# A change to a kernel

A Trainium2 kernel in raw Bass. Each change is traced through the code before it is run; then its result is given, and at the end why.

## The inputs

From the reference program:

~~~python
D_MODEL = 1024
BATCH = 1
SEQ = 256
DEPTH = 2
GRID_W = 64
CTX_LEN = 256
EPS = 1e-6
N_MOD = 6
HEAD_DIM = 64
N_Q_HEADS = 8
N_KV_HEADS = 2
Q_PER_KV = N_Q_HEADS // N_KV_HEADS
WINDOW = 128
ATTN_BLOCK = 128
BAND = 3 * ATTN_BLOCK
ROPE_BASE = 10000.0
FNET_GROUPS = 4
FNET_GROUP_DIM = 128
FNET_WIDTH = FNET_GROUPS * FNET_GROUP_DIM
HYENA_WIDTH = 512
HYENA_ORDER = 2
SHORT_CONV = 3
FILTER_EMB = 33
FILTER_BANDS = (FILTER_EMB - 1) // 2
FILTER_HIDDEN = 64
DECAY_TARGET = 1e-2
FAST_DECAY_PCT = 0.3
SLOW_DECAY_PCT = 1.5
ATTN_WIDTH = N_Q_HEADS * HEAD_DIM
KV_WIDTH = N_KV_HEADS * HEAD_DIM
N_BRANCHES = 3
Q_OFF = 0
K_OFF = Q_OFF + ATTN_WIDTH
V_OFF = K_OFF + KV_WIDTH
F_OFF = V_OFF + KV_WIDTH
H_OFF = F_OFF + FNET_WIDTH
G_OFF = H_OFF + (HYENA_ORDER + 1) * HYENA_WIDTH
IN_WIDTH = G_OFF + N_BRANCHES * D_MODEL
N_EXPERTS = 16
N_GROUPS = 4
EXPERTS_PER_GROUP = N_EXPERTS // N_GROUPS
TOP_K = 2
EXPERT_FF = 1024
EXPERT_BLOCK = 128
~~~

The reference program's inputs, by name, type and shape:

~~~text
x: float32 [1, 256, 1024]
c: float32 [1, 1024]
ctx: float32 [1, 256, 1024]
c_ctx: float32 [1024]
w_mod: float32 [2, 1024, 6144]
b_mod: float32 [2, 6144]
norm_mix: float32 [2, 1024]
norm_ffn: float32 [2, 1024]
w_in: float32 [2, 1024, 5888]
attn_sink: float32 [2, 8]
conv_w: float32 [2, 3, 1536]
conv_b: float32 [2, 1536]
filt_w1: float32 [2, 33, 64]
filt_b1: float32 [2, 64]
filt_freq: float32 [2, 64]
filt_w2: float32 [2, 64, 64]
filt_b2: float32 [2, 64]
filt_w3: float32 [2, 64, 2048]
hyena_bias: float32 [2, 2, 512]
w_branch_attn: float32 [2, 512, 1024]
w_branch_fnet: float32 [2, 512, 1024]
w_branch_hyena: float32 [2, 512, 1024]
w_out: float32 [2, 1024, 1024]
w_router: float32 [1024, 16]
b_router: float32 [16]
w_exp_gate: float32 [2, 16, 1024, 1024]
w_exp_up: float32 [2, 16, 1024, 1024]
w_exp_down: float32 [2, 16, 1024, 1024]
norm_final: float32 [1024]
~~~

## The kernel

This version passes the check below. Parts that the changes do not touch are left out, as marked.

~~~python
from contextlib import ExitStack
import concourse.bass as bass
from concourse import mybir
F32 = mybir.dt.float32
F32R = mybir.dt.float32r
I32 = mybir.dt.int32
ALU = mybir.AluOpType
ACT = mybir.ActivationFunctionType
AX = mybir.AxisListType
P = 128
D = 1024
KB = D // P
SEQ = 256
DEPTH = 2
HD = 64
NH = 8
NKV = 2
NE = 16
EPS = 1e-6
HY = 512
CH = 512
SLOT = KB * CH
HALF = SLOT // 2
N_RAW, N_SPLIT = 6, 3
PER_EXPERT = 12
PER_LAYER = PER_EXPERT * NE
W_OFF = {"q": 0, "kv": 512, "f": 768, "v": 1280, "x1": 1792, "x2": 2304, "ga": 2816, "gf": 3840, "gh": 4864}
ROWS_PER_PART = 64
OVER_BLOCKS = [3, 1]
MAGIC = 12582912.0
TWO_PI = (6.28125, 0.0019350051879882812, 3.019915981956753e-07)
INV_2PI = 0.15915494309189535
PI = 3.1415925
C_ID, C_TRI, C_ONE = 0, 128, 256
C_DFT = 384
C_INV = C_DFT + 2 * 6 * P
C_ROPE = C_INV + 4 * SEQ
C_MASK = C_ROPE + 2 * 4 * HD
C_EXP = C_MASK + 2 * 512
C_END = C_EXP + 64
FR0, FR1, FI0, FI1, FIZ, FRN = range(6)
def tokens_of(l):
    return [0, 1, 2, 3] if l < DEPTH - 1 else [0, 1]
def plan_jobs(l):
    T = tokens_of(l)
    S = list(range(len(T) // 2))
    out = []
    def job(who, *name):
        out.append((name, who))
    for tb in range(4):
        for half in range(2):
# ... lines 52 to 97 left out
        for half in range(2):
# ... lines 99 to 103 left out
        for half in range(2):
# ... lines 105 to 109 left out
def filter_jobs(l, g):
    taps = [[("f3", l, o, d, tt) for d in range(2) for tt in range(2)] for o in range(2)]
    spec = [[("fk", l, o, b) for b in range(5)] for o in range(2)]
    return [[("fl", l, 1)], [("fl", l, 2)], taps[0], [("fn", l, 0)], spec[0] + taps[1], [("fn", l, 1)], spec[1]][g]
OPENING = []
# ... lines 115 to 119 left out
def hybrid_kernel(nc, A, out):
# ... lines 121 to 127 left out
    DONE = {n: i + 1 for i, n in enumerate(order)}
# ... lines 129 to 132 left out
    def w_in(l, name, n, cols):
        o = W_OFF[name] + n * CH
        return A["w_in"][l, :, o:o + cols].rearrange("(k p) n -> p k n", p=P)
# ... lines 136 to 164 left out
    with ctx:
        def sb(name, shape, dt=F32):
            return ctx.enter_context(nc.sbuf_tensor(name, shape, dt))
        def sem(name):
            return ctx.enter_context(nc.semaphore(name))
        bank = [ctx.enter_context(nc.psum_tensor(f"bank{i}", [P, 512], F32)) for i in range(8)]
        ring_at = -(-nc.sbuf_base // 32) * 32
        ring = sb("ring", [P, 6 * SLOT])
# ... lines 173 to 180 left out
        ident = const[:, C_ID:C_ID + P]
# ... lines 182 to 188 left out
        M = 3 * SLOT
        def lent(a, n):
            return ring[:, M + a:M + a + n]
# ... lines 192 to 221 left out
        PT = work[:, 2048:3072].rearrange("p (i k n) -> p i k n", i=2, k=4)
# ... lines 223 to 240 left out
        xs = mixed[:, 0:2048].rearrange("p (i n) -> p i n", i=2)
        silu = mixed[:, 4096:5120].rearrange("p (i n) -> p i n", i=2)
        hexp = mixed[:, 5120:6144].rearrange("p (i n) -> p i n", i=2)
        hT_flat = hT[:, :, :].rearrange("p k n -> p (k n)")
        ys = work[:, 2048:4096].rearrange("p (i n) -> p i n", i=2)
        over_xT = work[:, 0:1024].rearrange("p (k n) -> p k n", k=KB)
        over_hT = hT_flat[:, 0:1024].rearrange("p (k n) -> p k n", k=KB)
        def parts(name, shape, at):
            return nc.alloc_sbuf_tensor_at(name, shape, F32R, offset=at)
        w_hi = parts("w_hi", [P, N_SPLIT, 4, CH], ring_at + 4 * M)
        w_lo = parts("w_lo", [P, N_SPLIT, 4, CH], ring_at + 4 * (M + N_SPLIT * HALF))
        hexpT_hi = parts("hexpT_hi", [P, 2, KB, P], hT_at)
        hexpT_lo = parts("hexpT_lo", [P, 2, KB, P], hT_at + 4 * 2048)
        xsT_hi = parts("xsT_hi", [P, 2, KB, P], mixed_at + 4 * 2048)
        xsT_lo = parts("xsT_lo", [P, 2, KB, P], work_at)
# ... lines 256 to 277 left out
        spec_dram = nc.dram_tensor("spec_dram", (DEPTH, P, 2 * 5 * HY), F32, kind="Internal").ap()
        mod_dram = nc.dram_tensor("mod_dram", (DEPTH, 2, 6, D), F32, kind="Internal").ap()
        hp_dram = nc.dram_tensor("hp_dram", (DEPTH * 2, SEQ + 2, 3 * HY), F32, kind="Internal").ap()
        ys_dram = nc.dram_tensor("ys_dram", (P * NE, D), F32, kind="Internal").ap()
        ys_over = [nc.dram_tensor(f"ys_over{l}", (P * NE * OVER_BLOCKS[l], D), F32, kind="Internal").ap()
                   for l in range(DEPTH)]
        h2_of = [nc.dram_tensor(f"h2_dram{l}", (P * len(tokens_of(l)), D), F32, kind="Internal").ap() for l in range(DEPTH)]
        row_tok_of = [nc.dram_tensor(f"row_tok{l}", (P * ROWS_PER_PART, 1), I32, kind="Internal").ap()
                      for l in range(DEPTH)]
        slot_loaded = [sem(f"slot_loaded{i}") for i in range(6)]
# ... lines 288 to 331 left out
        xt_mm = sem("xt_mm")
        xt_hi = sem("xt_hi")
        xt_lo = sem("xt_lo")
        hi_done = sem("hi_done")
        lo_done = sem("lo_done")
        w_used = sem("w_used")
        silu_done = sem("silu_done")
        h_done = sem("h_done")
        ht_mm = sem("ht_mm")
        ht_hi = sem("ht_hi")
        ht_lo = sem("ht_lo")
        ys_took = sem("ys_took")
# ... lines 344 to 354 left out
        T_BEFORE = [0, 4]
        ROWS_AT = {(0, 0): 0, (0, 1): 4, (1, 0): 8, (1, 1): 12}
        N_SMALL = 16 * 11
        def expert_w(l, name, e, n, rows=slice(0, D)):
            w = A[name]
            if isinstance(e, int):
                return w[l, e, rows, n * CH:(n + 1) * CH].rearrange("(k p) n -> p k n", p=P)
            return w[l, bass.ds(e, 1), rows, n * CH:(n + 1) * CH].rearrange("o (k p) n -> p (o k) n", p=P)
        def slot(s, cols=CH):
            return ring[:, s * SLOT:s * SLOT + KB * cols].rearrange("p (k n) -> p k n", k=KB)
        def raw(i):
            return ring[:, i * HALF:(i + 1) * HALF].rearrange("p (k n) -> p k n", k=4)
        EXPERT_CHUNKS = (("w_exp_gate", 0), ("w_exp_up", 0), ("w_exp_gate", 1), ("w_exp_up", 1),
                         ("w_exp_down", 0), ("w_exp_down", 1))
        def ready_at(e, p):
            if isinstance(e, int):
                p = p - 8 if e == NE else p
                return (PER_EXPERT * e - 4 if e else 0) + p + 1
            return e * PER_EXPERT + (p - 3)
        def position(e, p):
            if isinstance(e, int) and e == 0:
                return p
            return (p + 2 - (8 if isinstance(e, int) and e == NE else 0)) % N_RAW
        def turns(e):
            return 8 if isinstance(e, int) and e == 0 else PER_EXPERT
        @block.sync
        def _(sp):
            sp.dma_start(const[:, :], A["k_const"]).then_inc(const_loaded, 16)
            owner = [None] * 3
            def wait_slot(s):
                if owner[s] is not None:
                    sp.wait_ge(owner[s][0], owner[s][1])
            def conv_loads(l, c):
                T = tokens_of(l)
                i = 3 * T_BEFORE[l] + c * len(T)
                for b in range(2):
                    sp.wait_ge(hp_stored[b], 16 * (i + len(T)) // 2)
                if c > 0:
                    sp.wait_ge(conv_done, i)
                sp.dma_start(conv_w[:, 0:3, :], A["conv_w"][l, :, c * HY:(c + 1) * HY].partition_broadcast(P))\
                    .then_inc(convw_loaded, 16)
                sp.dma_start(conv_w[:, 3, :], A["conv_b"][l, c * HY:(c + 1) * HY].partition_broadcast(P))\
                    .then_inc(convw_loaded, 16)
                for tb in T:
                    if i >= 2:
                        sp.wait_ge(conv_done, i - 1)
                    for j in range(3):
                        r = (tb % 2) * P + j
                        sp.dma_start(stage[:, i % 2, j, :], hp_dram[2 * l + tb // 2, r:r + P, c * HY:(c + 1) * HY])\
                            .then_inc(stage_loaded[i % 2], 16)
                    i += 1
            n = 0
            for l in range(DEPTH):
                until = layer_start[l + 1] if l + 1 < DEPTH else len(mix)
                while n < until:
# ... lines 410 to 414 left out
                    else:
                        dst = slot(s, src.shape[-1])
                    sp.dma_start(dst, src).then_inc(slot_loaded[2 * s], 16)
                    owner[s] = (mm_done, DONE[last])
                    n += 1
                    if key[0] == "in" and key[2] in ("kv", "q", "f"):
                        conv_loads(key[1], ("kv", "q", "f").index(key[2]))
                def load(e, p):
                    name, half = EXPERT_CHUNKS[p // 2]
                    i = position(e, p) % N_RAW
                    if isinstance(e, int) and e == 0 and p < N_RAW:
                        wait_slot(i // 2)
                    else:
                        sp.wait_ge(lo_done, ready_at(e, p) + (l * PER_LAYER - N_RAW))
                    rows = slice(p % 2 * 512, p % 2 * 512 + 512)
                    sp.dma_start(raw(i), expert_w(l, name, e if p < 8 else e - 1, half, rows)).then_inc(slot_loaded[i], 16)
                def turn(e):
                    for p in range(turns(e)):
                        load(e, p)
# ... lines 434 to 441 left out
                o = over[l]
                sp.wait_ge(idx_ready, 2 * l + 2)
                busiest = sp.value_load(most[0:1, 0:1], min_val=0, max_val=512)
                with sp.If(busiest > P):
                    sp.wait_ge(w_used, (l + 1) * PER_LAYER)
                    def load_all(e, done):
                        if done is not None:
                            sp.wait_ge(o["d"], done)
                        for c, (name, half) in enumerate(EXPERT_CHUNKS):
                            sp.dma_start(slot(c), expert_w(l, name, e, half)).then_inc(o["w"], 16)
                    load_all(0, None)
                    with sp.Fori(1, NE) as e:
                        load_all(e, e)
                    if OVER_BLOCKS[l] > 1:
                        with sp.Fori(1, OVER_BLOCKS[l]) as b:
                            with sp.Fori(0, NE) as e:
                                load_all(e, b * NE + e)
                    sp.wait_ge(o["d"], NE * OVER_BLOCKS[l])
            sp.wait_ge(final_ready, 1)
            sp.dma_start(out[0, 0:P, :], final_rows[:, 0, :]).then_inc(out_stored, 16)
            sp.wait_ge(final_ready, 2)
            sp.dma_start(out[0, P:2 * P, :], final_rows[:, 1, :]).then_inc(out_stored, 16)
            sp.wait_ge(out_stored, 32)
        @block.gpsimd
        def _(pool):
# ... lines 467 to 479 left out
            for dst, src in small:
                pool.dma_start(dst, src).then_inc(small_loaded, 16)
            pool.dma_start(fcol[:, :, 1], A["filt_freq"].rearrange("l h -> h l")).then_inc(filt_loaded, 16)
            pool.dma_start(fcol[:, :, 2], A["filt_b2"].rearrange("l h -> h l")).then_inc(filt_loaded, 16)
# ... lines 484 to 491 left out
            for l in range(DEPTH):
                if l > 0:
                    pool.wait_ge(dve_took, TAKEN[("f3", l - 1, 1, 1, 1)])
                for dst, src in ((w1, A["filt_w1"][l]), (w2, A["filt_w2"][l]), (w3, A["filt_w3"][l]),
                                 (feats, A["k_feats"]), (decay, A["k_decay"].rearrange("p (i n) -> p i n", i=3))):
                    pool.dma_start(dst, src).then_inc(filt_loaded, 16)
                for o in range(2):
                    pool.wait_ge(dve_took, TAKEN[("fk", l, o, 4)])
# ... lines 500 to 506 left out
            def rows_of(l, j):
                return mod_dram[l, :, j, :].partition_broadcast(P)
            for l in range(DEPTH):
                T = tokens_of(l)
# ... lines 511 to 594 left out
        def _(act):
            took = [0]
            def take(name):
                assert taker[name] == "act" and TAKEN[name] == took[0] + 1, name
                took[0] += 1
                act.wait_ge(mm_done, DONE[name])
                return bank[(DONE[name] - 1) % 8]
# ... lines 602 to 614 left out
            def root(ph, nt):
                act.wait_ge(var_ready, ph + 1)
                nc.scalar.activation(stat[:, 2, 0:nt], stat[:, 1, 0:nt], ACT.Sqrt).then_inc(root_ready, 1)
            def transposed(l, ph, tbs):
                for tb in tbs:
                    for half in range(2):
                        b = take(("hT", l, ph, tb, half))
                        nc.scalar.activation(hT[:, 4 * half:4 * half + 4, tb * P:(tb + 1) * P],
                                             b[:, :].rearrange("p (k n) -> p k n", k=4), ACT.Copy)\
                            .then_inc(act_took, 1)
            for l in range(DEPTH):
                T = tokens_of(l)
# ... lines 627 to 647 left out
                for tb in T:
                    b = take(("qT", l, tb))
                    nc.scalar.activation(qT[:, :, tb * P:(tb + 1) * P], b[:, :].rearrange("p (j n) -> p j n", j=4),
                                         ACT.Copy).then_inc(act_took, 1)
                for s in range(len(T) // 2):
                    for g in range(5):
                        if g < 4:
                            b = take(("fp", l, s, g))
                            nc.scalar.activation(pq[:, g % 2, :], b[:, :], ACT.Copy).then_inc(act_took, 1)
                        if g > 0:
                            b = take(("fy", l, s, g - 1))
# ... lines 659 to 662 left out
                for i in range(len(heads) + 3):
# ... lines 664 to 677 left out
                    if 2 <= i < len(heads) + 2:
# ... lines 679 to 681 left out
                        nc.scalar.activation(PT[:, i % 2, 0:nk, :], b[:, 0:nk * P].rearrange("p (k n) -> p k n", k=nk),
                                             ACT.Copy).then_inc(act_took, 1)
                    if i >= 3 and heads[i - 3][1] == NH - 1 and heads[i - 3][0] > 0:
                        tb = heads[i - 3][0] - 1
                        b = take(("yaT", l, tb))
                        nc.scalar.activation(yaT[:, :, tb * P:(tb + 1) * P], b[:, :].rearrange("p (j n) -> p j n", j=4),
                                             ACT.Copy).then_inc(act_took, 1)
                b = take(("yaT", l, T[-1]))
                nc.scalar.activation(yaT[:, :, T[-1] * P:(T[-1] + 1) * P], b[:, :].rearrange("p (j n) -> p j n", j=4),
                                     ACT.Copy).then_inc(act_took, 1)
                for tb in T:
                    b = take(("yhT", l, tb))
                    nc.scalar.activation(yhT[:, :, tb * P:(tb + 1) * P], b[:, :].rearrange("p (j n) -> p j n", j=4),
                                         ACT.Copy).then_inc(act_took, 1)
                seq = [(br, n, tb) for br in range(3) for n in range(2) for tb in T]
                for i, key in enumerate(seq):
# ... lines 698 to 714 left out
                def high(e, p):
                    pos = position(e, p)
                    i = pos % N_RAW
                    if isinstance(e, int):
                        n = ready_at(e, p) - 1
                        act.wait_ge(slot_loaded[i], 16 * (loaded[i] + n // N_RAW + 1))
                    else:
                        act.wait_ge(slot_loaded[i], e * 32 + 16 * (loaded[i] + (p - 4 - i) // N_RAW + 1))
                    if isinstance(e, int) and ready_at(e, p) <= N_SPLIT:
                        act.wait_ge(dve_took, TAKEN[("o", l, 1, T[-1])])
                    else:
                        act.wait_ge(w_used, ready_at(e, p) + (Wb - N_SPLIT))
                    nc.scalar.activation(w_hi[:, pos % N_SPLIT, :, :], raw(i), ACT.Copy).then_inc(hi_done, 1)
                def take_xs(e, par):
                    for half in range(2):
                        act.wait_ge(xt_mm, e * 2 + (2 * Lb + half + 1))
                        nc.scalar.activation(xsT_hi[:, par, 4 * half:4 * half + 4, :],
                                             bank[2 + half][:, :].rearrange("p (k n) -> p k n", k=4), ACT.Copy)\
                            .then_inc(xt_hi, 1)
                def gate(e, n):
                    act.wait_ge(w_used, ready_at(e, 4 * n + 1) + Wb)
                    if not (isinstance(e, int) and e + Lb == 0):
                        act.wait_ge(h_done, e * 2 + (2 * Lb - 2 + n + 1))
                    nc.scalar.activation(silu[:, n, :], bank[2 + 2 * n][:, :], ACT.Silu).then_inc(silu_done, 1)
                def expert(e, par):
                    for p in range(turns(e)):
                        if p + 2 < turns(e):
                            high(e, p + 2)
                        else:
                            high_next(e, p + 2 - turns(e))
                        if p in (2, 6):
                            gate(e, p // 4)
                        if p == min(9, turns(e) - 1):
                            for half in range(2):
                                act.wait_ge(ht_mm, e * 2 + (2 * Lb + half + 1))
                                nc.scalar.activation(hexpT_hi[:, par, 4 * half:4 * half + 4, :],
                                                     bank[6 + half][:, :].rearrange("p (k n) -> p k n", k=4), ACT.Copy)\
                                    .then_inc(ht_hi, 1)
                            if not (isinstance(e, int) and e == NE - 1):
                                take_xs(e + 1, 1 - par)
                def high_next(e, p):
                    if isinstance(e, int) and e == NE - 1:
                        high(NE, 8 + p)
                    else:
                        high(e + 1, p)
# ... lines 760 to 792 left out
        def _(dve):
            steps = [0]
            took = [0]
            def link(ins):
                steps[0] += 1
                ins.then_inc(dve_step, 1)
                dve.wait_ge(dve_step, steps[0])
            def take(name):
                assert taker[name] == "dve" and TAKEN[name] == took[0] + 1, name
                took[0] += 1
                dve.wait_ge(mm_done, DONE[name])
                return bank[(DONE[name] - 1) % 8]
            def TT(o, a, b, op):
                return nc.vector.tensor_tensor(o, a, b, op)
            dve.wait_ge(small_loaded, N_SMALL)
            def modulation(l, c):
                take_row = take(("mod", l, c))
                row = mod_rows[l][:, c * CH:(c + 1) * CH]
                TT(row, take_row[0:2, :], row, ALU.add).then_inc(dve_took, 1)
                dve.wait_ge(dve_took, took[0])
                if c in (2, 3, 8, 9):
                    link(nc.vector.scalar_tensor_tensor(out=row, in0=row, scalar=1.0,
                                                        in1=norm_rows[:, l, c // 6, (c % 2) * CH:(c % 2 + 1) * CH],
                                                        op0=ALU.add, op1=ALU.mult))
# ... lines 817 to 846 left out
            def tap_norm(l, o):
                b = take(("fn", l, o))
                nc.vector.reciprocal(rnorm, b[:, :]).then_inc(dve_took, 1)
                dve.wait_ge(dve_took, took[0])
            def tap_spectra(l, o):
                if l:
                    dve.wait_ge(spec_stored, 16 * (o + 1))
                for k in range(5):
                    b = take(("fk", l, o, k))
                    TT(spectra[:, o, k, :], b[:, :], rnorm, ALU.mult).then_inc(dve_took, 1)
                    dve.wait_ge(dve_took, took[0])
            def filter_step(l, g):
                if g < 2:
                    hidden_layer(l, g)
                elif g == 2:
                    taps(l, 0)
                elif g in (3, 5):
                    tap_norm(l, g // 4)
                elif g == 4:
                    tap_spectra(l, 0)
                    taps(l, 1)
                else:
                    tap_spectra(l, 1)
# ... lines 870 to 884 left out
            def norm(l, p, tbs):
                ph = 2 * l + p
                inverse_rms(ph, tbs)
                dve.wait_ge(ab_loaded, 32 * (ph + 1))
                for k, tb in enumerate(tbs):
                    if k >= 2:
                        dve.wait_ge(mm_done, DONE[("hT", l, p, tbs[k - 2], 1)])
                        if p == 1:
                            dve.wait_ge(h2_stored[k % 2], 16 * (T_BEFORE[l] // 2 + k // 2))
                    link(nc.vector.scalar_tensor_tensor(out=hrow[:, k % 2, :], in0=x[:, tb, :], scalar=stat[:, 3, k:k + 1],
                                                        in1=A_bc[:, tb // 2, :], op0=ALU.mult, op1=ALU.mult))
                    TT(hrow[:, k % 2, :], hrow[:, k % 2, :], B_bc[:, tb // 2, :], ALU.add).then_inc(rows_ready, 1)
# ... lines 897 to 916 left out
            for l in range(DEPTH):
                T = tokens_of(l)
# ... lines 919 to 962 left out
                def finish_block(tb, i):
                    n = T_BEFORE[l] + i
                    dve.wait_ge(sink_exp, n + 1)
                    dve.wait_ge(exp_done, NH * (n + 1))
                    link(TT(att[:, i % 2, 5, :], att[:, i % 2, 2, :], att[:, i % 2, 4, :], ALU.add))
                    link(nc.vector.reciprocal(att[:, i % 2, 5, :], att[:, i % 2, 5, :]))
                    dve.wait_ge(dve_took, took[0])
                    y3 = ya[:, i % 2, :].rearrange("p (h d) -> p h d", h=NH)
                    TT(y3, y3, att[:, i % 2, 5, :].unsqueeze(2).broadcast_to([P, NH, HD]), ALU.mult).then_inc(ya_ready, 1)
# ... lines 972 to 1060 left out
                def r(i):
                    return rt[:, i, 0:w16]
                def r4(i):
                    return r(i).rearrange("p (q i) -> p q i", i=4)
                def r16(i):
                    return r(i).rearrange("p (t e) -> p t e", e=NE)
                def beats(val, res, k):
                    for j in range(4):
                        if j < 3:
                            link(TT(res[j][:, :, j + 1:4], val[:, :, j:j + 1].broadcast_to([P, k, 3 - j]),
                                    val[:, :, j + 1:4], ALU.is_ge))
                        if j > 0:
                            link(TT(res[j][:, :, 0:j], val[:, :, j:j + 1].broadcast_to([P, k, j]), val[:, :, 0:j],
                                    ALU.is_gt))
# ... lines 1075 to 1085 left out
                def q4(i):
                    return rt4[:, i, 0:nt * 4].rearrange("p (t g) -> p t g", g=4)
# ... lines 1088 to 1136 left out
                def low(e, p):
                    pos = position(e, p)
                    dve.wait_ge(hi_done, ready_at(e, p) + Wb)
                    TT(w_lo[:, pos % N_SPLIT, :, :], raw(pos % N_RAW), w_hi[:, pos % N_SPLIT, :, :].bitcast(F32),
                       ALU.subtract).then_inc(lo_done, 1)
                def low_next(e, p):
                    if isinstance(e, int) and e == NE - 1:
                        low(NE, 8 + p)
                    else:
                        low(e + 1, p)
                def take_ys(e, par, n):
                    dve.wait_ge(w_used, ready_at(e + 1, 9 + 2 * n) + Wb)
                    if n == 0 and not (isinstance(e, int) and e < 2):
                        dve.wait_ge(ys_stored[par], (e - par) * 8 + 8 * Lb)
                    nc.vector.tensor_copy(ys[:, par, n * CH:(n + 1) * CH], bank[n][:, :]).then_inc(ys_took, 1)
                def hidden(e, n):
                    dve.wait_ge(silu_done, e * 2 + (2 * Lb + n + 1))
                    dve.wait_ge(w_used, ready_at(e, 4 * n + 3) + Wb)
                    if not (isinstance(e, int) and e + Lb == 0):
                        dve.wait_ge(ht_mm, e * 2 + (2 * Lb - 2 + n + 1))
                    TT(hexp[:, n, :], bank[3 + 2 * n][:, :], silu[:, n, :], ALU.mult).then_inc(h_done, 1)
                def low_of(bk, hi, lo, half, par, made, out_sem, v):
                    dve.wait_ge(made, v)
                    part = slice(4 * half, 4 * half + 4)
                    TT(lo[:, par, part, :], bk[:, :].rearrange("p (k n) -> p k n", k=4),
                       hi[:, par, part, :].bitcast(F32), ALU.subtract).then_inc(out_sem, 1)
                def low_xs(e, par):
                    for half in range(2):
                        low_of(bank[2 + half], xsT_hi, xsT_lo, half, par, xt_hi, xt_lo, e * 2 + (2 * Lb + half + 1))
                def expert(e, par):
                    for p in range(turns(e)):
                        if p + 2 < turns(e):
                            low(e, p + 2)
                        else:
                            low_next(e, p + 2 - turns(e))
                        if p == 1 and not (isinstance(e, int) and e < 2):
                            take_ys(e - 2, par, 1)
                        if p == 4:
                            hidden(e, 0)
                        if p == min(8, turns(e) - 1):
                            hidden(e, 1)
                        if p == min(9, turns(e) - 1):
                            for half in range(2):
                                low_of(bank[6 + half], hexpT_hi, hexpT_lo, half, par, ht_hi, ht_lo,
                                       e * 2 + (2 * Lb + half + 1))
                            if not (isinstance(e, int) and e == NE - 1):
                                low_xs(e + 1, 1 - par)
                        if p == 10:
                            take_ys(e - 1, 1 - par, 0)
                low_xs(0, 0)
                low(0, 0)
                low(0, 1)
# ... lines 1189 to 1192 left out
                    expert(i * 2 + 1, 1)
                expert(NE - 2, 0)
                expert(NE - 1, 1)
                low(NE, 10)
                low(NE, 11)
                take_ys(NE - 2, 0, 1)
                take_ys(NE - 1, 1, 0)
                take_ys(NE - 1, 1, 1)
                o = over[l]
                dve.wait_ge(idx_ready, 2 * l + 2)
                busiest = dve.value_load(most[0:1, 0:1], min_val=0, max_val=512)
                with dve.If(busiest > P):
                    dve.wait_ge(ys_stored[0], 8 * (Lb + NE))
                    with dve.Fori(0, OVER_BLOCKS[l] * NE) as k:
                        dve.wait_ge(o["s"], k + 1)
# ... lines 1208 to 1211 left out
                        for n in range(2):
                            t = nc.vector.tensor_copy(ys[:, 0, n * CH:(n + 1) * CH], bank[n][:, :])
                        t.then_inc(o["ys"], 1)
                dve.wait_ge(g_loaded, 16 * (2 * l + 2))
                dve.wait_ge(got_ready, l + 1)
# ... lines 1217 to 1231 left out
        def _(pe):
            at = [0]
            def begin(*name):
                i = at[0]
                assert order[i] == name, (order[i], name)
                if i >= 8:
                    old = order[i - 8]
                    pe.wait_ge(act_took if taker[old] == "act" else dve_took, TAKEN[old])
                at[0] += 1
                return bank[i % 8]
            def mm(o, a, b, first, last):
                return nc.tensor.matmul(o, a, b, start=first, stop=last)
            def wait_chunk(key):
                s, v = slot_at[key]
                pe.wait_ge(slot_loaded[2 * s], v)
                return s
            def turn(dst, src, n):
                for j in range(n):
                    ins = nc.tensor.transpose(dst[:, j * P:(j + 1) * P], src[:, j * P:(j + 1) * P], ident)
                return ins
            pe.wait_ge(const_loaded, 16)
            pe.wait_ge(c_ready, 1)
            def modulation(l, c):
                w = slot(wait_chunk(("mod", l, c)))
                b = begin("mod", l, c)
                for k in range(KB):
                    ins = mm(b[0:2, :], c_act[:, k, :], w[:, k, :], k == 0, k == KB - 1)
                ins.then_inc(mm_done, 1)
            def taps(l, o):
                pe.wait_ge(sin_out, 2 * l + 2)
                for d in range(2):
                    for tt in range(2):
                        b = begin("f3", l, o, d, tt)
                        mm(b[:, :], hid[0:64, 3, tt * P:(tt + 1) * P],
                           w3[:, (2 * o + d) * HY:(2 * o + d + 1) * HY], True, True).then_inc(mm_done, 1)
            def tap_norm(l, o):
                pe.wait_ge(abs_ready, 8 * l + 4 * o + 4)
                b = begin("fn", l, o)
                for i in range(4):
                    ins = mm(b[:, :], ones, filt_abs[:, i // 2, i % 2, :], i == 0, i == 3)
                ins.then_inc(mm_done, 1)
            def tap_spectra(l, o):
                pe.wait_ge(pm_ready, 2 * l + o + 1)
                for k, (blk, sign) in enumerate(((FR0, 0), (FR1, 0), (FIZ, 1), (FI1, 1), (FRN, 0))):
                    b = begin("fk", l, o, k)
                    for tt in range(2):
                        ins = mm(b[:, :], dft[:, tt, blk, :], filt_pm[:, sign, tt, :], tt == 0, tt == 1)
                    ins.then_inc(mm_done, 1)
# ... lines 1280 to 1299 left out
            for l in range(DEPTH):
                T = tokens_of(l)
                nt = len(T)
                Lb = NE * l
                def turn_rows(p, tbs):
                    for k, tb in enumerate(tbs):
                        pe.wait_ge(rows_ready, ROWS_AT[l, p] + k + 1)
                        for half in range(2):
                            b = begin("hT", l, p, tb, half)
                            turn(b, hrow[:, k % 2, half * 512:(half + 1) * 512], 4).then_inc(mm_done, 1)
                def project(key, tb, name, cols=CH):
                    s, _ = slot_at[key]
                    w = slot(s, cols)
                    b = begin(*name)
                    for k in range(KB):
                        ins = mm(b[:, 0:cols], hT[:, k, tb * P:(tb + 1) * P], w[:, k, :], k == 0, k == KB - 1)
                    ins.then_inc(mm_done, 1)
# ... lines 1317 to 1360 left out
                def turn_ya(k):
                    pe.wait_ge(ya_ready, T_BEFORE[l] + k + 1)
                    b = begin("yaT", l, T[k])
                    turn(b, ya[:, k % 2, :], 4).then_inc(mm_done, 1)
# ... lines 1365 to 1407 left out
                for k, tb in enumerate(T):
                    pe.wait_ge(y_ready, 2 * T_BEFORE[l] + nt + k + 1)
                    b = begin("yhT", l, tb)
                    turn(b, z[:, tb, 0, :], 4).then_inc(mm_done, 1)
                pe.wait_ge(act_took, TAKEN[("yhT", l, T[-1])])
                for br in range(3):
# ... lines 1414 to 1425 left out
                for k, tb in enumerate(T):
                    pe.wait_ge(merged_ready, 2 * T_BEFORE[l] + nt + k + 1)
                    for half in range(2):
                        b = begin("mT", l, tb, half)
                        turn(b, merged[:, tb, half * 512:(half + 1) * 512], 4).then_inc(mm_done, 1)
                for n in range(2):
                    wait_chunk(("o", l, n))
# ... lines 1433 to 1454 left out
                def turn_xs(e, par):
                    if isinstance(e, int):
                        pe.wait_ge(xs_loaded[par], 8 * Lb + 16 * (e // 2 + 1))
                    else:
                        pe.wait_ge(xs_loaded[par], (e - par) * 8 + (8 * Lb + 16))
                    if not (isinstance(e, int) and e == 0):
                        pe.wait_ge(h_done, e * 2 + (2 * Lb - 1))
                    for half in range(2):
                        turn(bank[2 + half], xs[:, par, half * 512:(half + 1) * 512], 4).then_inc(xt_mm, 1)
                def product(bk, hi, lo, e, p, par):
                    pe.wait_ge(lo_done, ready_at(e, p) + Wb)
                    i = position(e, p) % N_SPLIT
                    for k in range(4):
                        kk = 4 * (p % 2) + k
                        first = p % 2 == 0 and k == 0
                        mm(bk[:, :], hi[:, par, kk, :], w_hi[:, i, k, :], first, False)
                        mm(bk[:, :], hi[:, par, kk, :], w_lo[:, i, k, :], False, False)
                        ins = mm(bk[:, :], lo[:, par, kk, :], w_hi[:, i, k, :], False, p % 2 == 1 and k == 3)
                    ins.then_inc(w_used, 1)
                def gate_up(e, par):
                    pe.wait_ge(xt_lo, e * 2 + (2 * Lb + 2))
                    for p in range(8):
                        if p == 4 and not (isinstance(e, int) and e == 0):
                            pe.wait_ge(h_done, e * 2 + 2 * Lb)
                        product(bank[2 + p // 2], xsT_hi, xsT_lo, e, p, par)
                def down(e, par, n):
                    pe.wait_ge(ht_lo, e * 2 + (2 * Lb + 2))
                    if not (isinstance(e, int) and e + Lb == 0):
                        pe.wait_ge(ys_took, e * 2 + (2 * Lb - 2 + n + 1))
                    for p in (8 + 2 * n, 9 + 2 * n):
                        product(bank[n], hexpT_hi, hexpT_lo, e + 1, p, par)
                def turn_h(e):
                    for half in range(2):
                        pe.wait_ge(h_done, e * 2 + (2 * Lb + half + 1))
                        if not (isinstance(e, int) and e == 0):
                            pe.wait_ge(ht_lo, e * 2 + (2 * Lb - 2 + half + 1))
                        turn(bank[6 + half], hexp[:, half, :], 4).then_inc(ht_mm, 1)
                turn_xs(0, 0)
                gate_up(0, 0)
                turn_h(0)
                turn_xs(1, 1)
                def expert(e, par, last=False):
                    gate_up(e, par)
                    down(e - 1, 1 - par, 0)
                    turn_h(e)
                    if not last:
                        turn_xs(e + 1, 1 - par)
                    down(e - 1, 1 - par, 1)
# ... lines 1503 to 1509 left out
                down(NE - 1, 1, 1)
                pe.wait_ge(ys_took, 2 * (Lb + NE))
                o = over[l]
                pe.wait_ge(idx_ready, 2 * l + 2)
                busiest = pe.value_load(most[0:1, 0:1], min_val=0, max_val=512)
                with pe.If(busiest > P):
                    with pe.Fori(0, OVER_BLOCKS[l] * NE) as k:
                        pe.wait_ge(o["xs"], k * 16 + 16)
                        for half in range(2):
                            t = turn(bank[2 + half], xs[:, 0, half * 512:(half + 1) * 512], 4)
# ... lines 1520 to 1534 left out
                        t.then_inc(o["d"], 1)
                    pe.wait_ge(o["ys"], OVER_BLOCKS[l] * NE)
_INS = ['x', 'c', 'ctx', 'c_ctx', 'w_mod', 'b_mod', 'norm_mix', 'norm_ffn', 'w_in', 'attn_sink', 'conv_w', 'conv_b',
        'filt_w1', 'filt_b1', 'filt_freq', 'filt_w2', 'filt_b2', 'filt_w3', 'hyena_bias', 'w_branch_attn',
        'w_branch_fnet', 'w_branch_hyena', 'w_out', 'w_router', 'b_router', 'w_exp_gate', 'w_exp_up', 'w_exp_down',
        'norm_final']
def _constants():
# ... lines 1542 to 1570 left out
    for half, pos in ((0, t // 64), (1, t % 64)):
# ... lines 1572 to 1580 left out
    const[:, C_EXP:C_END] = np.tile(np.arange(16), 4)[None]
# ... lines 1582 to 1588 left out
    pos = np.arange(256, dtype=f32)
# ... lines 1590 to 1602 left out
def kernel(**inputs):
# ... lines 1604 to 1609 left out
    for name in _INS:
        a = _np.ascontiguousarray(inputs[name])
        arrays[f"in_{name}_dram"] = a
        aps[name] = nc.dram_tensor(f"in_{name}_dram", a.shape, _mybir.dt.from_np(a.dtype), kind="ExternalInput").ap()
    for name, a in _constants().items():
        arrays[f"in_{name}_dram"] = a
        aps[name] = nc.dram_tensor(f"in_{name}_dram", a.shape, _mybir.dt.from_np(a.dtype), kind="ExternalInput").ap()
    out = nc.dram_tensor("out_0_dram", (1, SEQ, D), _mybir.dt.float32, kind="ExternalOutput").ap()
# ... lines 1618 to 1621 left out
~~~

## The check

Each version is built for the chip and then run in the instruction-level simulator with its race detector on. The run must end, and the outputs must be finite and agree with the reference within bounds. A version can fail by a data race, a semaphore race, a deadlock, NaN or inf, wrong values, a read of memory that it has not written, or a refusal by the build. The simulator fills memory that was never written with NaN and refuses most reads of bytes that still belong to an earlier tile.

## Change 1, to the kernel above

~~~diff
--- before.py
+++ after.py
@@ -247,8 +247,8 @@
         over_hT = hT_flat[:, 0:1024].rearrange("p (k n) -> p k n", k=KB)
         def parts(name, shape, at):
             return nc.alloc_sbuf_tensor_at(name, shape, F32R, offset=at)
-        w_hi = parts("w_hi", [P, N_SPLIT, 4, CH], ring_at + 4 * M)
-        w_lo = parts("w_lo", [P, N_SPLIT, 4, CH], ring_at + 4 * (M + N_SPLIT * HALF))
+        w_hi = parts("w_hi", [P, N_SPLIT, HALF], ring_at + 4 * M)
+        w_lo = parts("w_lo", [P, N_SPLIT, HALF], ring_at + 4 * (M + N_SPLIT * HALF))
         hexpT_hi = parts("hexpT_hi", [P, 2, KB, P], hT_at)
         hexpT_lo = parts("hexpT_lo", [P, 2, KB, P], hT_at + 4 * 2048)
         xsT_hi = parts("xsT_hi", [P, 2, KB, P], mixed_at + 4 * 2048)
@@ -355,17 +355,23 @@
         T_BEFORE = [0, 4]
         ROWS_AT = {(0, 0): 0, (0, 1): 4, (1, 0): 8, (1, 1): 12}
         N_SMALL = 16 * 11
-        def expert_w(l, name, e, n, rows=slice(0, D)):
+        def expert_w(l, name, e, n):
             w = A[name]
             if isinstance(e, int):
-                return w[l, e, rows, n * CH:(n + 1) * CH].rearrange("(k p) n -> p k n", p=P)
-            return w[l, bass.ds(e, 1), rows, n * CH:(n + 1) * CH].rearrange("o (k p) n -> p (o k) n", p=P)
+                return w[l, e, :, n * CH:(n + 1) * CH].rearrange("(k p) n -> p k n", p=P)
+            return w[l, bass.ds(e, 1), :, n * CH:(n + 1) * CH].rearrange("o (k p) n -> p (o k) n", p=P)
         def slot(s, cols=CH):
             return ring[:, s * SLOT:s * SLOT + KB * cols].rearrange("p (k n) -> p k n", k=KB)
+        def quarter_w(l, name, e, q):
+            rows = slice(2 * P * q, 2 * P * (q + 1))
+            if isinstance(e, int):
+                return A[name][l, e, rows, :].rearrange("(p k) n -> p (k n)", k=2)
+            return A[name][l, bass.ds(e, 1), rows, :].rearrange("o (p k) n -> p (o k n)", k=2)
         def raw(i):
-            return ring[:, i * HALF:(i + 1) * HALF].rearrange("p (k n) -> p k n", k=4)
+            return ring[:, i * HALF:(i + 1) * HALF]
         EXPERT_CHUNKS = (("w_exp_gate", 0), ("w_exp_up", 0), ("w_exp_gate", 1), ("w_exp_up", 1),
                          ("w_exp_down", 0), ("w_exp_down", 1))
+        EXPERT_W = ("w_exp_gate", "w_exp_up", "w_exp_down")
         def ready_at(e, p):
             if isinstance(e, int):
                 p = p - 8 if e == NE else p
@@ -420,14 +426,13 @@
                     if key[0] == "in" and key[2] in ("kv", "q", "f"):
                         conv_loads(key[1], ("kv", "q", "f").index(key[2]))
                 def load(e, p):
-                    name, half = EXPERT_CHUNKS[p // 2]
                     i = position(e, p) % N_RAW
                     if isinstance(e, int) and e == 0 and p < N_RAW:
                         wait_slot(i // 2)
                     else:
                         sp.wait_ge(lo_done, ready_at(e, p) + (l * PER_LAYER - N_RAW))
-                    rows = slice(p % 2 * 512, p % 2 * 512 + 512)
-                    sp.dma_start(raw(i), expert_w(l, name, e if p < 8 else e - 1, half, rows)).then_inc(slot_loaded[i], 16)
+                    sp.dma_start(raw(i), quarter_w(l, EXPERT_W[p // 4], e if p < 8 else e - 1, p % 4))\
+                        .then_inc(slot_loaded[i], 16)
                 def turn(e):
                     for p in range(turns(e)):
                         load(e, p)
@@ -724,26 +729,27 @@
                         act.wait_ge(dve_took, TAKEN[("o", l, 1, T[-1])])
                     else:
                         act.wait_ge(w_used, ready_at(e, p) + (Wb - N_SPLIT))
-                    nc.scalar.activation(w_hi[:, pos % N_SPLIT, :, :], raw(i), ACT.Copy).then_inc(hi_done, 1)
+                    nc.scalar.activation(w_hi[:, pos % N_SPLIT, :], raw(i), ACT.Copy).then_inc(hi_done, 1)
                 def take_xs(e, par):
                     for half in range(2):
                         act.wait_ge(xt_mm, e * 2 + (2 * Lb + half + 1))
                         nc.scalar.activation(xsT_hi[:, par, 4 * half:4 * half + 4, :],
                                              bank[2 + half][:, :].rearrange("p (k n) -> p k n", k=4), ACT.Copy)\
                             .then_inc(xt_hi, 1)
-                def gate(e, n):
-                    act.wait_ge(w_used, ready_at(e, 4 * n + 1) + Wb)
+                def gate(e):
+                    act.wait_ge(w_used, ready_at(e, 3) + Wb)
                     if not (isinstance(e, int) and e + Lb == 0):
-                        act.wait_ge(h_done, e * 2 + (2 * Lb - 2 + n + 1))
-                    nc.scalar.activation(silu[:, n, :], bank[2 + 2 * n][:, :], ACT.Silu).then_inc(silu_done, 1)
+                        act.wait_ge(h_done, e * 2 + 2 * Lb)
+                    for n in range(2):
+                        nc.scalar.activation(silu[:, n, :], bank[2 + 2 * n][:, :], ACT.Silu).then_inc(silu_done, 1)
                 def expert(e, par):
                     for p in range(turns(e)):
                         if p + 2 < turns(e):
                             high(e, p + 2)
                         else:
                             high_next(e, p + 2 - turns(e))
-                        if p in (2, 6):
-                            gate(e, p // 4)
+                        if p == 4:
+                            gate(e)
                         if p == min(9, turns(e) - 1):
                             for half in range(2):
                                 act.wait_ge(ht_mm, e * 2 + (2 * Lb + half + 1))
@@ -1137,24 +1143,26 @@
                 def low(e, p):
                     pos = position(e, p)
                     dve.wait_ge(hi_done, ready_at(e, p) + Wb)
-                    TT(w_lo[:, pos % N_SPLIT, :, :], raw(pos % N_RAW), w_hi[:, pos % N_SPLIT, :, :].bitcast(F32),
+                    TT(w_lo[:, pos % N_SPLIT, :], raw(pos % N_RAW), w_hi[:, pos % N_SPLIT, :].bitcast(F32),
                        ALU.subtract).then_inc(lo_done, 1)
                 def low_next(e, p):
                     if isinstance(e, int) and e == NE - 1:
                         low(NE, 8 + p)
                     else:
                         low(e + 1, p)
-                def take_ys(e, par, n):
-                    dve.wait_ge(w_used, ready_at(e + 1, 9 + 2 * n) + Wb)
-                    if n == 0 and not (isinstance(e, int) and e < 2):
+                def take_ys(e, par):
+                    dve.wait_ge(w_used, ready_at(e + 1, 11) + Wb)
+                    if not (isinstance(e, int) and e < 2):
                         dve.wait_ge(ys_stored[par], (e - par) * 8 + 8 * Lb)
-                    nc.vector.tensor_copy(ys[:, par, n * CH:(n + 1) * CH], bank[n][:, :]).then_inc(ys_took, 1)
-                def hidden(e, n):
-                    dve.wait_ge(silu_done, e * 2 + (2 * Lb + n + 1))
-                    dve.wait_ge(w_used, ready_at(e, 4 * n + 3) + Wb)
+                    for n in range(2):
+                        nc.vector.tensor_copy(ys[:, par, n * CH:(n + 1) * CH], bank[n][:, :]).then_inc(ys_took, 1)
+                def hidden(e):
+                    dve.wait_ge(silu_done, e * 2 + (2 * Lb + 2))
+                    dve.wait_ge(w_used, ready_at(e, 7) + Wb)
                     if not (isinstance(e, int) and e + Lb == 0):
-                        dve.wait_ge(ht_mm, e * 2 + (2 * Lb - 2 + n + 1))
-                    TT(hexp[:, n, :], bank[3 + 2 * n][:, :], silu[:, n, :], ALU.mult).then_inc(h_done, 1)
+                        dve.wait_ge(ht_mm, e * 2 + 2 * Lb)
+                    for n in range(2):
+                        TT(hexp[:, n, :], bank[3 + 2 * n][:, :], silu[:, n, :], ALU.mult).then_inc(h_done, 1)
                 def low_of(bk, hi, lo, half, par, made, out_sem, v):
                     dve.wait_ge(made, v)
                     part = slice(4 * half, 4 * half + 4)
@@ -1170,19 +1178,15 @@
                         else:
                             low_next(e, p + 2 - turns(e))
                         if p == 1 and not (isinstance(e, int) and e < 2):
-                            take_ys(e - 2, par, 1)
-                        if p == 4:
-                            hidden(e, 0)
+                            take_ys(e - 2, par)
                         if p == min(8, turns(e) - 1):
-                            hidden(e, 1)
+                            hidden(e)
                         if p == min(9, turns(e) - 1):
                             for half in range(2):
                                 low_of(bank[6 + half], hexpT_hi, hexpT_lo, half, par, ht_hi, ht_lo,
                                        e * 2 + (2 * Lb + half + 1))
                             if not (isinstance(e, int) and e == NE - 1):
                                 low_xs(e + 1, 1 - par)
-                        if p == 10:
-                            take_ys(e - 1, 1 - par, 0)
                 low_xs(0, 0)
                 low(0, 0)
                 low(0, 1)
@@ -1195,9 +1199,8 @@
                 expert(NE - 1, 1)
                 low(NE, 10)
                 low(NE, 11)
-                take_ys(NE - 2, 0, 1)
-                take_ys(NE - 1, 1, 0)
-                take_ys(NE - 1, 1, 1)
+                take_ys(NE - 2, 0)
+                take_ys(NE - 1, 1)
                 o = over[l]
                 dve.wait_ge(idx_ready, 2 * l + 2)
                 busiest = dve.value_load(most[0:1, 0:1], min_val=0, max_val=512)
@@ -1458,37 +1461,45 @@
                     else:
                         pe.wait_ge(xs_loaded[par], (e - par) * 8 + (8 * Lb + 16))
                     if not (isinstance(e, int) and e == 0):
-                        pe.wait_ge(h_done, e * 2 + (2 * Lb - 1))
+                        pe.wait_ge(h_done, e * 2 + 2 * Lb)
                     for half in range(2):
-                        turn(bank[2 + half], xs[:, par, half * 512:(half + 1) * 512], 4).then_inc(xt_mm, 1)
+                        turn_rows_of(bank[2 + half], xs[:, par, half * 512:(half + 1) * 512]).then_inc(xt_mm, 1)
+                def turn_rows_of(dst, src):
+                    s4 = src.rearrange("p (q i k) -> p q k i", q=2, k=2)
+                    for j in range(4):
+                        ins = nc.tensor.transpose(dst[:, j * P:(j + 1) * P], s4[:, j // 2, j % 2, :], ident)
+                    return ins
                 def product(bk, hi, lo, e, p, par):
                     pe.wait_ge(lo_done, ready_at(e, p) + Wb)
                     i = position(e, p) % N_SPLIT
-                    for k in range(4):
-                        kk = 4 * (p % 2) + k
-                        first = p % 2 == 0 and k == 0
-                        mm(bk[:, :], hi[:, par, kk, :], w_hi[:, i, k, :], first, False)
-                        mm(bk[:, :], hi[:, par, kk, :], w_lo[:, i, k, :], False, False)
-                        ins = mm(bk[:, :], lo[:, par, kk, :], w_hi[:, i, k, :], False, p % 2 == 1 and k == 3)
+                    for k in range(2):
+                        kk = 2 * (p % 4) + k
+                        first = p % 4 == 0 and k == 0
+                        for n in range(2):
+                            cols = slice(k * D + n * CH, k * D + (n + 1) * CH)
+                            mm(bk[n][:, :], hi[:, par, kk, :], w_hi[:, i, cols], first, False)
+                            mm(bk[n][:, :], hi[:, par, kk, :], w_lo[:, i, cols], False, False)
+                        for n in range(2):
+                            cols = slice(k * D + n * CH, k * D + (n + 1) * CH)
+                            ins = mm(bk[n][:, :], lo[:, par, kk, :], w_hi[:, i, cols], False, p % 4 == 3 and k == 1)
                     ins.then_inc(w_used, 1)
                 def gate_up(e, par):
                     pe.wait_ge(xt_lo, e * 2 + (2 * Lb + 2))
                     for p in range(8):
-                        if p == 4 and not (isinstance(e, int) and e == 0):
-                            pe.wait_ge(h_done, e * 2 + 2 * Lb)
-                        product(bank[2 + p // 2], xsT_hi, xsT_lo, e, p, par)
-                def down(e, par, n):
+                        up = p // 4
+                        product((bank[2 + up], bank[4 + up]), xsT_hi, xsT_lo, e, p, par)
+                def down(e, par, part):
                     pe.wait_ge(ht_lo, e * 2 + (2 * Lb + 2))
                     if not (isinstance(e, int) and e + Lb == 0):
-                        pe.wait_ge(ys_took, e * 2 + (2 * Lb - 2 + n + 1))
-                    for p in (8 + 2 * n, 9 + 2 * n):
-                        product(bank[n], hexpT_hi, hexpT_lo, e + 1, p, par)
+                        pe.wait_ge(ys_took, e * 2 + 2 * Lb)
+                    for p in (8 + 2 * part, 9 + 2 * part):
+                        product((bank[0], bank[1]), hexpT_hi, hexpT_lo, e + 1, p, par)
                 def turn_h(e):
                     for half in range(2):
                         pe.wait_ge(h_done, e * 2 + (2 * Lb + half + 1))
                         if not (isinstance(e, int) and e == 0):
                             pe.wait_ge(ht_lo, e * 2 + (2 * Lb - 2 + half + 1))
-                        turn(bank[6 + half], hexp[:, half, :], 4).then_inc(ht_mm, 1)
+                        turn_rows_of(bank[6 + half], hexp[:, half, :]).then_inc(ht_mm, 1)
                 turn_xs(0, 0)
                 gate_up(0, 0)
                 turn_h(0)
~~~

### Trace

1. Hunks in order.
- `w_hi`, `w_lo` become `[P, N_SPLIT, HALF]`: same bytes, same offsets.
- `expert_w` loses `rows`; `quarter_w`, `EXPERT_W` are new; `raw` becomes flat `[P, 2048]`.
- SP `load`: one chunk is now 256 rows by 1024 columns.
- ACT `high`: flat operands. `gate(e)`: both halves, on `w_used`, `h_done`, `silu_done`, at p == 4.
- DVE `low` flat; `take_ys(e, par)` and `hidden(e)` do both halves; call sites and the tail move.
- PE: `turn_xs` waits one `h_done` more; `turn_rows_of` uses a stride-2 source; `product` fills two banks; `gate_up`, `down`, `turn_h` follow; `down` waits for two more halves in one count.

2. Do loaded rows match the transposed operands? `"(p k) n -> p (k n)"` with k=2 puts row 256q+2i+k of quarter q in partition i, at k*1024+n; 2*1024 = 2048 = `HALF`. `turn_rows_of` views 512 columns as `(q i k)`, so block j takes column 512*half + 256*(j//2) + 2i + j%2, stored at kk = 4*half + j. `product` uses `kk = 2 * (p % 4) + k`: p%4=3, k=1 gives kk=7, half 1, j=3, column 768+2i+1, which equals row 256*3+2i+1. The contraction agrees for x and for `hexp`. `EXPERT_W[p // 4]` yields gate, up, down for p 0-3, 4-7, 8-11.

3. Are the new operands legal? The transpose source is [128,128] with element step 2 in SBUF, partitions from dim 0. Each matmul writes 512 fp32 columns, one whole bank. `start` is given once per bank (p%4=0, k=0, first product of each n), so the interleaved groups sit in separate banks and do not clear each other's bits. `load_all` calls `expert_w` with four arguments, which still fits.

4. Banks of the gate and up products. p 0-3 fill banks 2 and 4, p 4-7 fill 3 and 5. `gate` reads `bank[2 + 2 * n]` after `w_used` of p=3; `hidden` reads `bank[3 + 2 * n]` after p=7. Could `gate_up(e)` overwrite bank 4 or 5 before `hidden(e-1)` has read? The p == 4 wait is gone, but `turn_xs(e)`, earlier on PE, now waits `h_done >= e*2 + 2*Lb`, both halves of e-1; `hidden` itself follows `silu_done`. Closed for e >= 1. For e = 0 the gathered `xs` rows follow from routing; its lines are left out, so nothing further is claimed there.

5. `silu` and `hexp` reuse. `gate` waits `h_done` for both halves of e-1, and `hidden` waits `ht_mm >= e*2 + 2*Lb`, both turns of e-1. Closed.

6. Counts in layer 0 (taking base 0). `ready_at(1,0)` = 9, `ready_at(1,11)` = 20, `ready_at(15,11)` = 188; for e = 16, `p - 8`, so `ready_at(16,8)` = 189 and `ready_at(16,11)` = 192. One `w_used` per product: 8 + 15*12 + 4 = 192. Agrees.

7. A middle trip, e = 5, for a cycle. PE: `gate_up(5)`, then `down(4, .., 0)`, which waits `ys_took >= 8`, both halves of experts 0 to 3. DVE does `take_ys(3)` at p == 1, after `low(5,3)`. `low(5,3)` needs `high(5,3)`, which needs `w_used >= ready_at(5,0)`: the first product of `gate_up(5)`, ahead of that `down`. `take_ys(3)` itself needs `ready_at(4,11)`, the last product of PE's previous expert. `hidden(5)` at p == 8 follows `low(5,10)`, which needs product (5,7), also before the `down`. No cycle here. First trip: `down(0,..)` skips the wait in layer 0.

8. The last trip has a different DVE order. In `expert(15, 1)` the p == 1 call is `take_ys(13)`, so `ys_took` stands at 28. The old p == 10 call, which took half 0 of expert 14, is removed. The tail is:
`low(NE, 10)`, `low(NE, 11)`, `take_ys(NE - 2, 0)`, `take_ys(NE - 1, 1)`.
PE's `down(15, 1, 0)` waits `ys_took >= e * 2 + 2 * Lb` = 30, so it needs both copies of `take_ys(14)`. Can DVE reach them before that `down` runs?
- `low(16,10)` waits `hi_done >= 191`; `high(16,10)` waits `w_used >= 191 - 3` = 188, the last product of `down(14, .., 1)`. That can be met.
- `low(16,11)` waits `hi_done >= 192`; `high(16,11)` waits `w_used >= ready_at(e, p) + (Wb - N_SPLIT)` = 189.
- 189 is the increment of product (16,8), the first product inside `down(15, 1, 0)`.

9. Does another increment break the ring? `w_used` is raised only in `product`, in PE program order, and the 188 earlier products all precede (16,8). `ys_took` is raised only by `take_ys` in the printed code; the overflow path uses `o["ys"]`. The 192nd `hi_done` needs all 192 `high` calls, the one for (16,11) included. PE lines with the first-part call of `down` are partly left out, but product (16,8) is made by `down` with part 0, which carries the 30 wait.

10. Was this open before? The old first `down` of expert 15 waited only for 29, met by `take_ys(14, .., 0)` at p == 10 of DVE's `expert(15)`; product 189 then ran, `high(16,11)` followed, and half 1 came after `low(NE, 11)`. The merge moved that first half behind the low part which depends on the products.

11. Remaining place: banks 0 and 1 in `down` are refilled only after `ys_took` for both halves; `take_ys` waits for product 11. No race found there.

12. Forecast: on every schedule of layer 0, PE waits for `ys_took` 30, DVE for `hi_done` 192, and ACT for `w_used` 189, each holding what the next needs. The arithmetic layout and bank accesses checked close, so nothing certain is met earlier. The run should stop at the end of the first layer's experts, in a deadlock.

Verdict before the run: it deadlocks (chance of passing: 3 in 100).

### Result

The version deadlocked.

~~~text
DeadlockException: Deadlock detected!
simulate(): machine quiescent with 7 timeline(s) still parked — deadlock:
  Core 0: DVE waits for ACT, ACT waits for PE, PE waits for DVE.
  The program has branches, so an instruction said to be still to come may never run.
  Core 0: DVE is stuck at I-4499 (TensorTensor, kernel.py:812): hi_done (Sem157) is 191 and must be >= 192. ACT I-2101 (Activation, kernel.py:732) would add 1, but ACT is stuck at it; 72 more instructions would add to it.
  Core 0: ACT is stuck at I-2101 (Activation, kernel.py:732): w_used (Sem159) is 188 and must be >= 189. PE I-8642 (Matmult, kernel.py:1246) would add 1, but comes 12 instructions after I-8630, where PE is stuck; 75 more instructions would add to it.
  Core 0: PE is stuck at I-8630 (EventSemaphore, just before kernel.py:1246): ys_took (Sem165) is 28 and must be >= 30. DVE I-4502 (TensorCopy, kernel.py:1158) would add 1, but comes 2 instructions after I-4499, where DVE is stuck; 19 more instructions would add to it.
  Core 0: SP is stuck at I-413 (DMACopy, kernel.py:423): lo_done (Sem158) is 191 and must be >= 192. DVE I-4499 (TensorTensor, kernel.py:812) would add 1, but DVE is stuck at it; 96 more instructions would add to it.
  Core 0: PL is stuck at I-871 (DMACopy, kernel.py:558): ys_took (Sem165) is 28 and must be >= 30. DVE I-4502 (TensorCopy, kernel.py:1158) would add 1, but comes 2 instructions after I-4499, where DVE is stuck; 19 more instructions would add to it.
~~~

## Trying a fix

Step 8 already found this cycle. The message matches it: DVE's `low(NE, 11)` is stuck at `hi_done` 191 of 192, ACT at `w_used` 188 of 189, and PE's first-part `down` at `ys_took` 28 of 30. `take_ys(NE - 2, 0)` has to precede `low(NE, 11)`.

~~~diff
--- before.py
+++ after.py
@@ -1199,6 +1199,6 @@
                 expert(NE - 1, 1)
                 low(NE, 10)
+                take_ys(NE - 2, 0)
                 low(NE, 11)
-                take_ys(NE - 2, 0)
                 take_ys(NE - 1, 1)
                 o = over[l]
~~~

`take_ys(NE - 2, 0)` needs `w_used` 188, which PE reaches with the 190 low parts made by DVE's `expert(NE - 1, 1)`, and `ys_stored[0]` 112, from experts up to 12. It raises `ys_took` to 30, so product 189 releases the last high part. All totals stay the same. The remaining risk is a later fault in the left-out lines, or in layer 1 or the final values, which the deadlock hid; the printed layout and counts agree. Chance of passing: 88 in 100.

The patched version passed the check.

The run confirms the reordering cures the ring: the two copies no longer wait for the part that needs them, and the check passed; the patched version was not run on a chip. DVE's last low part now waits behind those copies; nothing of the change is lost. "190 low parts made by" is false: 190 is the running `lo_done`; that call makes 12. "experts up to 12" rests on left-out Pool lines.

## Why change 1 failed

The deciding rule comes from the code: each engine stops at an unmet wait, so a call that raises a count has to stand before any wait on its own engine that can be met only by work behind the consumer's wait for that raise. Before the change, the p == 10 call `take_ys(e - 1, 1 - par, 0)` supplied the half that part 0 needed. A chip would hang too (not run); the Trainium skill's page on debugging hangs names unsatisfiable semaphore waits as a usual cause.

The trace in hindsight. The forecast was right, and steps 8 and 9 decided it. Step 1 is false in "`down` waits for two more halves in one count": the old count was `e * 2 + (2 * Lb - 2 + n + 1)`, so only part 0 rises, by one, and part 1 is unchanged. Steps 4 and 9 touched left-out lines and marked them. The patched version's pass supports the layout and bank reasoning of steps 2 to 5, in the simulator only.

To carry over. When two calls that raise a count are merged and the consumer's wait is raised to cover both, retrace the loop trips and the unrolled tail: the merged call must stand before any wait on its own engine that can be met only by work behind the consumer's wait.
